# A change to a kernel

A Trainium2 kernel in raw Bass. Each change is traced through the code before it is run; then its result is given, and at the end why.

## The inputs

From the reference program:

~~~python
D_MODEL = 1024
BATCH = 1
SEQ = 512
DEPTH = 1
N_MEM = 256
D_MIX = D_MODEL
POOL_WIDTH = D_MIX // 2
POOL_WINDOWS = (2, 4, 8, 16)
POOL_GROUPS = len(POOL_WINDOWS)
POOL_GROUP_DIM = POOL_WIDTH // POOL_GROUPS
SGU_WIDTH = D_MIX - POOL_WIDTH
SGU_HEADS = 4
SGU_HEAD_DIM = SGU_WIDTH // SGU_HEADS
CHUNK = 128
D_IN_PROJ = POOL_WIDTH + 2 * SGU_WIDTH
XATTN_HEADS = 4
XATTN_HEAD_DIM = D_MODEL // XATTN_HEADS
D_FF = 2816
CONV_WIDTH = 3
EPS = 1e-6
ATTN_HEADS = 8
HEAD_DIM = 64
ATTN_WIDTH = ATTN_HEADS * HEAD_DIM
CONV_WIDTH_2 = D_MODEL - ATTN_WIDTH
CONV_KERNEL = 31
FFN_KERNEL = 3
BLOCK_Q = 128
IN_WIDTH = 3 * ATTN_WIDTH + 2 * CONV_WIDTH_2
_drawn_inputs = setup_inputs
def setup_inputs(seed=0):
    out = dict(first_inputs(seed))
    for name, value in second_inputs(seed + 1).items():
        if name != "x":
            out[name + "_2"] = value
    return out
def setup_inputs(seed=0):
    import zlib
    import numpy as np
    out = dict(_drawn_inputs(seed))
    spreads = {}
    factors = {'sgu_g': 3.735,
     'sgu_b': 2.856,
     'norm_xattn_g': 8.0,
     'mem_norm_g': 7.955,
     'conv_b': 4.377,
     'norm1_g_2': 5.606,
     'q_norm_g_2': 8.0,
     'k_norm_g_2': 8.0,
     'conv_dw_b_2': 8.0,
     'conv_ln_g_2': 24.484,
     'conv_ln_b_2': 47.431,
     'norm2_g_2': 5.4,
     'ffn_dw_b_2': 31.167,
     'norm_ffn_g': 3.893}
    for name, (base, spread) in spreads.items():
        noise = np.random.default_rng([zlib.crc32(name.encode()), seed]).standard_normal(out[name].shape)
        drawn = base * np.exp(spread * noise) if base else spread * noise
        out[name] = __import__('jax').numpy.asarray(drawn.astype(out[name].dtype))
    for name, factor in factors.items():
        out[name] = (out[name] * factor).astype(out[name].dtype)
    return out
~~~

## The kernel

This version passes the check below. Parts that the changes do not touch are left out, as marked.

~~~python
from contextlib import ExitStack
import concourse.bass as bass
import numpy as np
from concourse import mybir
F32 = mybir.dt.float32
F32R = mybir.dt.float32r
ACT = mybir.ActivationFunctionType
ALU = mybir.AluOpType
AX = mybir.AxisListType
P = 128
D = 1024
DT = D // P
SEQ = 512
ST = SEQ // P
MEM = 256
# ... lines 16 to 23 left out
HD = 64
TAPS = 31
FFN_CHUNKS = (8, 8, 6)
BLK = 8 * P
RING = 4
AUX = 4
# ... lines 30 to 34 left out
X_SUM_BANK = 6
# ... lines 36 to 42 left out
X_SCORES = (6, 4)
X_VALUES = 2
FAR_BELOW = -1e30
INV = (0, 1, 2, 3)
# ... lines 47 to 54 left out
FFN_BLOCKS = 2 * FT + DT * len(FFN_CHUNKS)
# ... lines 56 to 60 left out
BLOCKS = FFN2 + FFN_BLOCKS
USE_LAG = 4
# ... lines 63 to 72 left out
NORM_MIX, NORM_MEM, NORM_XATTN, NORM_FFN, NORM_ONE, NORM_FINAL, NORM_TWO = range(7)
TILE0 = {NORM_MIX: 0, NORM_MEM: 8, NORM_XATTN: 16, NORM_FFN: 24, NORM_ONE: 32, NORM_TWO: 40}
SQ0 = {NORM_MIX: 0, NORM_MEM: 8, NORM_XATTN: 16, NORM_FFN: 24, NORM_ONE: 32, NORM_TWO: 40}
# ... lines 76 to 97 left out
def build(nc, a_mem, a_x, a_cols, a_mats, a_corr, a_w, a_out):
    ctx = ExitStack()
    with ctx:
# ... lines 101 to 105 left out
        w_hi = sb("w_hi", [P, RING, BLK], F32R)
        w_lo = sb("w_lo", [P, RING, BLK], F32R)
        h = sb("h", [P, DT, SEQ])
        xg_hi = sb("xg_hi", [P, DT, SEQ], F32R)
        xg_lo = sb("xg_lo", [P, DT, SEQ], F32R)
        with nc.sbuf_tensor("y_free", [P, 2, DT * SEQ], F32) as y_free:
            pass
        y_hi = sb("y_hi", [P, DT, SEQ], F32R)
        y_lo = sb("y_lo", [P, DT, SEQ], F32R)
# ... lines 115 to 117 left out
        memg_hi = y_hi[:, 4:8, :].rearrange("p a (b t) -> p (a b) t", b=2)
        memg_lo = y_lo[:, 4:8, :].rearrange("p a (b t) -> p (a b) t", b=2)
# ... lines 120 to 138 left out
        def x_value_part(half, hd, m, d):
            at = (hd % 2) * 2 * P + d * P
            return half[:, 4 + 2 * (hd // 2) + m, at:at + P]
        def x_probs_t(half, hd, m):
            return (y_hi, y_lo)[half][:, 2 + m, :] if hd < 2 else (xg_hi, xg_lo)[half][:, m, :]
# ... lines 144 to 185 left out
        ps = ctx.enter_context(nc.psum_tensor("ps", [P, 8, SEQ], F32))
# ... lines 187 to 190 left out
        loaded_first, first_hi, loaded_gains = sem("loaded_first"), sem("first_hi"), sem("loaded_gains")
        loaded_cols, loaded_mats = sem("loaded_cols"), sem("loaded_mats")
        w_loaded = [sem(f"w_loaded{s}") for s in range(RING)]
        w_hi_ready, w_lo_half, w_lo_ready = sem("w_hi_ready"), sem("w_lo_half"), sem("w_lo_ready")
        blocks_done, banks_freed = sem("blocks_done"), sem("banks_freed")
        consts0, consts, rounded, gain_ready = sem("consts0"), sem("consts"), sem("rounded"), sem("gain_ready")
        vstep = sem("vstep")
        tile_hi, tile_lo = sem("tile_hi"), sem("tile_lo")
# ... lines 199 to 220 left out
        final_done = sem("final_done")
        stored = sem("stored")
        TILES = ((0, 0, 512), (1, 0, 384), (2, 0, 256), (1, 384, 128))
        AT = (0, 512, 1024, 896)
        STICKS = 6
        SCANS = (3, 2, 0, 1)
        def stick_of(hd):
            n = hd % STICKS
            return stick_slab[:, n, :] if n < 3 else stick_last if n == 3 else y_free[:, n - 4, 4 * SEQ:4 * SEQ + STICK]
        def backwards(ap):
            return bass.AP(ap.tensor, ap.offset + ap.shape[1] - 1, [ap.ap[0], (-1, ap.shape[1])])
        def z_of(hd):
            return ps[:, 3 * (hd % 2):3 * (hd % 2) + 3, :].rearrange("p a t -> p (a t)")[:, 0:STICK]
        QK_BANK = (4, 5, 6, 7, 6, 7, 6, 7)
        VALUE_BANK = (6, 6, 6, 0)
        LN_BANK = 6
        OUT2_FIRST_BANK = 7
        ln_total = squares[:, 0:SEQ]
        CONV_BANK = (6, 7)
        mem_bc = final_bc[:, 0:MEM]
        def out_bank(first, m):
            return OUT2_FIRST_BANK if first + m == WOUT2 else m % RING
        def x_loaded(m):
            return loaded_x[m if m < 2 else 1 + m // 2]
        def conv_acc(i):
            return ps[:, CONV_BANK[i], :] if i < 2 else conv[:, i, :]
        Y_MIX, Y_X, Y_F1, Y_MIX2, Y_F2 = 0, 8, 16, 16 + FT, 24 + FT
        block = ctx.enter_context(nc.Block())
        @block.sync
        def _(sp):
            sp.dma_start(w_raw[:, 0, 0:SEQ], a_w[0][:, 0:SEQ]).then_inc(loaded_first, 16)
            sp.dma_start(h[:, 0, :], a_x[:, 0, :]).then_inc(loaded_x[0], 16)
            sp.dma_start(w_raw[:, 0, SEQ:BLK], a_w[0][:, SEQ:BLK]).then_inc(w_loaded[0], 16)
            sp.dma_start(h[:, 1, :], a_x[:, 1, :]).then_inc(loaded_x[1], 16)
            for b in range(1, RING):
                sp.dma_start(w_raw[:, b, :], a_w[b]).then_inc(w_loaded[b], 16)
                sp.dma_start(h[:, 2 * b:2 * b + 2, :], a_x[:, 2 * b:2 * b + 2, :]).then_inc(loaded_x[b + 1], 16)
            sp.dma_start(mem[:, 0:4, :], a_mem[:, 0:4, :]).then_inc(loaded_mem0, 16)
            sp.dma_start(mem[:, 4:8, :], a_mem[:, 4:8, :]).then_inc(loaded_mem1, 16)
            for b in range(RING, 2 * RING):
                sp.wait_ge(w_lo_ready, b + 1 - RING)
                sp.dma_start(w_raw[:, b - RING, :], a_w[b]).then_inc(w_loaded[b - RING], 16)
            sp.dma_start(mats, a_mats).then_inc(loaded_mats, 16)
            sp.dma_start(corr[:], a_corr).then_inc(loaded_mats, 16)
            def weights(region):
                for first, end, width in region:
                    with sp.Fori(0, (end - first) // RING) as i:
                        for s in range(RING):
                            sp.wait_ge(w_lo_ready, i * RING + (first + s + 1 - RING))
                            sp.dma_start(w_raw[:, s, 0:width], a_w[i * RING + (first + s)][:, 0:width]).then_inc(w_loaded[s], 16)
            weights(((2 * RING, FFN1 + FFN_BLOCKS - DT, BLK), (FFN1 + FFN_BLOCKS - DT, GLU, FFN_CHUNKS[-1] * P),
                     (GLU, QK + RING, BLK)))
            for s in range(RING):
                if s == 2:
                    sp.wait_ge(v2_ready, ST)
                    sp.wait_ge(v2_first, 1)
                    sp.dma_start(v2_before[1:113, :, :], v2[0:112, :, :]).then_inc(v2_shifted, 16)
                    sp.dma_start(v2_before[113:P, :, :], v2[112:P - 1, :, :]).then_inc(v2_shifted, 16)
                    sp.dma_start(v2_before[0:1, 1:ST, :], v2[P - 1:P, 0:ST - 1, :]).then_inc(v2_shifted, 16)
                sp.wait_ge(w_lo_ready, QK + s + 1)
# ... lines 281 to 290 stand in the diff
                pool.wait_ge(w_hi_ready, b + 1)
                for half, done in ((slice(0, BLK // 2), w_lo_half), (slice(BLK // 2, BLK), w_lo_ready)):
                    nc.gpsimd.tensor_tensor(w_lo[:, s, half], w_raw[:, s, half], w_hi[:, s, half].bitcast(F32),
                                            ALU.subtract).then_inc(done, 1)
            def weights_lo_for(first, n):
                n = min(n, BLOCKS - RING - first)
                if n > 0:
                    with pool.Fori(0, n // RING) as i:
                        for s in range(RING):
                            pool.wait_ge(blocks_done, i * RING + (first + s + 1))
                            weights_lo(i * RING + (first + s + RING), s)
            def rstd(n, sizes=ST, at=0):
                pool.wait_ge(var_ready, n + 1)
                nc.gpsimd.tensor_tensor(rcol[:, n, 0:sizes], var[:, at:at + sizes], minus_half[:, 0:sizes],
# ... lines 305 to 318 left out
            pool.wait_ge(w_lo_ready, 1)
            for b in range(1, RING):
                weights_lo(b, b)
            def weights_lo_next(b):
                pool.wait_ge(blocks_done, b + 1)
                weights_lo(b + RING, b % RING)
            weights_lo_next(0)
            rstd(NORM_MIX)
# ... lines 327 to 358 left out
            for i in range(1, 4):
# ... lines 360 to 362 left out
                nc.gpsimd.tensor_tensor(ln_total, conv[:, 0, :] if i == 1 else ln_total, conv[:, i, :],
                                        ALU.add).then_inc(ln_added if i < 3 else ln_total_ready, 1)
# ... lines 365 to 368 left out
        def _(act):
            act.dma_start(cols[:, 0:GAINS], a_cols[:, 0:GAINS]).then_inc(loaded_gains, 16)
            def weights_hi(b, s, use):
                if b >= RING:
                    act.wait_ge(blocks_done, b + 1 - RING)
                act.wait_ge(w_loaded[s], 16 * (use + 1))
                nc.scalar.activation(w_hi[:, s, :], w_raw[:, s, :], ACT.Copy).then_inc(w_hi_ready, 1)
            def weights_hi_for(b):
                b += RING
                if b < BLOCKS:
                    weights_hi(b, b % RING, b // RING)
            def weights_hi_loop(i, first, s):
                act.wait_ge(blocks_done, i * RING + (first + s + 1))
                act.wait_ge(w_loaded[s], i * 16 + 16 * (first // RING + 2))
                nc.scalar.activation(w_hi[:, s, :], w_raw[:, s, :], ACT.Copy).then_inc(w_hi_ready, 1)
            def weights_hi_run(first, n):
                n = min(n, BLOCKS - RING - first)
                if n > 0:
                    with act.Fori(0, n // RING) as i:
# ... lines 388 to 393 left out
            def split_gain(dst, src, gain):
                nc.scalar.activation(dst, src, ACT.Copy, scale=gain).then_inc(tile_hi, 1)
            def residual(first, norm, gain):
                for m in range(DT):
# ... lines 398 to 400 left out
                    split_gain(xg_hi[:, m, :], new, gain(m))
                    act.wait_ge(copied, R0[norm] + m + 1)
                    square(h[:, m, :], 1.0, SQ0[norm] + m)
                    weights_hi_for(first + m)
            def ffn(first, both):
# ... lines 406 to 409 left out
                for first_b, n, pair0, down in ffn_plan(first):
                    with act.Fori(0, n // 2) as i:
                        for j in range(2):
# ... lines 413 to 419 left out
                            act.wait_ge(banks_freed, i * RING + (first_b + s + 1 - USE_LAG))
                            nc.scalar.activation(acc[:, s, :], acc[:, s, :], ACT.Silu).then_inc(f_silu, 1)
                            act.wait_ge(f_prod, pair + (f0 + 1))
                            nc.scalar.activation(y_hi[:, bass.ds(i * 2 + j, 1), :].rearrange("p a t -> p (a t)"),
                                                 prod[:, j, :], ACT.Copy).then_inc(y_hi_ready, 1)
                            weights_hi_loop(i, first_b, s + 1)
                    if down != ffn_plan(first)[-1][3] or not both:
                        weights_hi_run(down, DT)
            def x_hi(m):
                act.wait_ge(x_loaded(m), 16)
                split_gain(xg_hi[:, m, :], h[:, m, :], col("norm_mix_g", m))
            def x_square(m):
                square(h[:, m, :], 1.0, SQ0[NORM_MIX] + m)
            act.wait_ge(loaded_first, 16)
            nc.scalar.activation(w_hi[:, 0, 0:SEQ], w_raw[:, 0, 0:SEQ], ACT.Copy).then_inc(first_hi, 1)
            act.wait_ge(loaded_gains, 16)
# ... lines 436 to 443 stand in the diff
                for m in (2 * b, 2 * b + 1):
                    x_hi(m)
                    x_square(m)
            act.dma_start(cols[:, GAINS:], a_cols[:, GAINS:]).then_inc(loaded_cols, 16)
            for m in range(DT):
                if m in (0, 4):
                    act.wait_ge((loaded_mem0, loaded_mem1)[m // 4], 16)
                split_gain(memg_hi[:, m, :], mem[:, m, :], col("mem_norm_g", m))
                square(mem[:, m, :], 1.0, SQ0[NORM_MEM] + m)
                if m in (1, 4, 7):
                    weights_hi_for(m // 3)
            nc.scalar.preload_act_table_set("gelu_and_others")
            weights_hi_for(3)
            for t in range(ST):
# ... lines 458 to 467 left out
            for t in range(4):
                act.wait_ge(banks_freed, INU_FREED[t])
                nc.scalar.activation(u[:, t, :], u[:, t, :], ACT.Gelu).then_inc(u_gelu, 1)
                weights_hi_for(INU[t])
                if t == 0:
                    for g in range(4):
                        act.wait_ge(pool_done, g + 1)
                        nc.scalar.activation(y_hi[:, g, :], ps[:, AUX + g, :], ACT.Copy,
# ... lines 476 to 479 left out
            act.wait_ge(blocks_done, WOUT)
            for g in range(4):
                act.wait_ge(sgu_prod, g + 1)
                nc.scalar.activation(y_hi[:, 4 + g, :], u[:, g, :], ACT.Copy).then_inc(y_hi_ready, 1)
# ... lines 484 to 492 left out
            def x_values_hi(pair):
                act.wait_ge(blocks_done, WQ)
                for m in range(MT):
                    nc.scalar.activation(y_hi[:, 4 + 2 * pair + m, :], v1[:, m, pair * SEQ:(pair + 1) * SEQ],
# ... lines 497 to 510 left out
            def x_result(hd):
                for d in range(2):
                    act.wait_ge(x_out, 2 * hd + (2 if hd % 2 else d + 1))
                    nc.scalar.activation(y_hi[:, 2 * hd + d, :], ps[:, X_VALUES + d, :], ACT.Copy).then_inc(y_hi_ready, 1)
# ... lines 515 to 544 left out
            for i in range(4):
                weights_hi_for(GLU + 2 * i)
                act.wait_ge(banks_freed, GLU + 2 * i + 1 - USE_LAG)
                nc.scalar.activation(k2[:, i, :], k2[:, i, :], ACT.Sigmoid).then_inc(glu_sig, 1)
                weights_hi_for(GLU + 2 * i + 1)
                act.wait_ge(banks_freed, GLU + 2 * i + 2 - USE_LAG)
# ... lines 551 to 556 left out
            act.wait_ge(blocks_done, V2 + 4)
# ... lines 558 to 581 left out
            def qk_squares_of(t):
                act.wait_ge(banks_freed, QK + t + 1 - USE_LAG)
# ... lines 584 to 589 left out
            def pair_values_hi(j):
                act.wait_ge(s_out, j + 1)
                nc.scalar.activation(y_hi[:, j, :], ps[:, VALUE_BANK[j], :], ACT.Copy).then_inc(y_hi_ready, 1)
# ... lines 593 to 657 left out
            for i in range(4):
# ... lines 659 to 662 left out
                nc.scalar.activation(y_hi[:, 4 + i, :], conv[:, i, :], ACT.Copy).then_inc(y_hi_ready, 1)
# ... lines 664 to 666 left out
        def _(dve):
            own = Count()
            def multiply_by_rstd(out, b, bank, width=SEQ, by=rstd_bc):
                dve.wait_ge(blocks_done, b + 1)
                return nc.vector.tensor_tensor(out, ps[:, bank, 0:width], by[:, 0:width], ALU.mult)
            def add_squares(n, which, first, width=SEQ):
# ... lines 673 to 676 left out
                else:
                    dve.wait_ge(sq_added, n)
                    nc.vector.tensor_tensor(dst, dst, sq[:, n % 2, 0:width], ALU.add).then_inc(sq_added, 1)
            def add_squares_in_bank(n, bank, which, m, width=SEQ):
                dve.wait_ge(sq_ready, n + 1)
                total, square_in = ps[:, bank, 0:width], sq[:, n % 2, 0:width]
                out = ssq[:, which, 0:width] if m == DT - 1 else total
                if m == 0:
                    nc.vector.tensor_copy(out, square_in).then_inc(sq_added, 1)
                else:
                    dve.wait_ge(sq_added, n)
                    nc.vector.tensor_tensor(out, total, square_in, ALU.add).then_inc(sq_added, 1)
            def split_gain_lo(n, dst, src, gain, hi, done=tile_lo):
                dve.wait_ge(tile_hi, n + 1)
# ... lines 691 to 695 left out
            def variance(n, count, sizes=ST):
                dve.wait_ge(sums_ready, n + 1 if n <= NORM_ONE else n)
                nc.vector.tensor_scalar(var[:, 0:sizes], ps[:, AUX, 0:sizes], 1.0 / count, EPS * EPS if n == NORM_ONE else EPS,
                                        ALU.mult, ALU.add).then_inc(var_ready, 1)
# ... lines 700 to 705 left out
            def residual_squares(norm, m):
                n = SQ0[norm] + m
# ... lines 708 to 710 left out
                for kind in kinds:
# ... lines 712 to 716 left out
                    else:
                        dve.wait_ge(done, m if kind != kinds[-1] else n)
                        nc.vector.scalar_tensor_tensor(out=out, in0=square_in, scalar=weight, in1=total, op0=ALU.mult,
                                                       op1=ALU.add).then_inc(done, 1)
            def residual(first, norm, gain):
                for m in range(DT):
                    new = ps[:, out_bank(first, m), :]
                    dve.wait_ge(blocks_done, first + m + 1)
                    if norm == NORM_TWO:
                        nc.vector.scalar_tensor_tensor(out=new, in0=h[:, m, :], scalar=col("final_norm_g", m), in1=new,
                                                       op0=ALU.mult, op1=ALU.add).then_inc(summed, 1)
                    else:
                        nc.vector.tensor_tensor(new, new, h[:, m, :], ALU.add).then_inc(summed, 1)
                    if m > 0:
                        residual_squares(norm, m - 1)
                    split_gain_lo(TILE0[norm] + m, xg_lo[:, m, :], new, gain(m), xg_hi[:, m, :], banks_freed)
                residual_squares(norm, DT - 1)
            def ffn(first, both):
                w, n_w = ("conv_w", 2 * FT) if both else ("ffn_dw_w_2", FT)
                f0, y0, s0, c0 = (0, Y_F1, 0, 0) if both else (FT, Y_F2, 2 * FT, 2 * FT)
                for first_b, n, pair0, down in ffn_plan(first):
                    with dve.Fori(0, n // 2) as i:
                        own.enter(i, 4 if both else 2)
                        for j in range(2):
# ... lines 741 to 745 left out
                            for v in convolved:
                                dve.wait_ge(f_base, (pair * 2 if both else pair) + (c0 + v + 1))
                                nc.vector.scalar_tensor_tensor(out=acc[:, s + v, 1:], in0=ps[:, s + v, 0:SEQ - 1],
                                                               scalar=col(w, pair + (n_w + v * FT)),
                                                               in1=acc[:, s + v, 1:], op0=ALU.mult, op1=ALU.add).then_inc(vstep, 1)
                                own.tick()
                            for v in convolved:
                                dve.wait_ge(vstep, own.now() - (convolved[-1] - v))
                                nc.vector.scalar_tensor_tensor(out=acc[:, s + v, 2:], in0=ps[:, s + v, 0:SEQ - 2],
                                                               scalar=col(w, pair + v * FT),
                                                               in1=acc[:, s + v, 2:], op0=ALU.mult, op1=ALU.add).then_inc(banks_freed, 1)
                            dve.wait_ge(f_silu, pair + (f0 + 1))
                            if both:
                                dve.wait_ge(banks_freed, b + (2 - USE_LAG))
                                nc.vector.tensor_tensor(prod[:, j, :], acc[:, s, :], acc[:, s + 1, :], ALU.mult).then_inc(f_prod, 1)
                            else:
# ... lines 762 to 764 left out
                                nc.vector.memset(tiny[:, 3, 0:1], 0.0).then_inc(banks_freed, 1)
                            y = y_lo[:, bass.ds(i * 2 + j, 1), :].rearrange("p a t -> p (a t)")
                            yh = y_hi[:, bass.ds(i * 2 + j, 1), :].rearrange("p a t -> p (a t)")
# ... lines 768 to 770 left out
                    if down != ffn_plan(first)[-1][3]:
                        for m in range(DT):
                            dve.wait_ge(blocks_done, down + m + 1)
                            nc.vector.tensor_tensor(h[:, m, :], ps[:, m % RING, :], h[:, m, :], ALU.add).then_inc(banks_freed, 1)
            nc.vector.memset(slab[:, 16 * SEQ:16 * SEQ + 6 * WP].rearrange("p (m t) -> p m t", t=WP)[:, :, 0:PAD], 0.0).then_inc(vstep, 1)
            own.tick()
            dve.wait_ge(first_hi, 1)
            nc.vector.tensor_tensor(w_lo[:, 0, 0:SEQ], w_raw[:, 0, 0:SEQ], w_hi[:, 0, 0:SEQ].bitcast(F32),
                                    ALU.subtract).then_inc(w_lo_half, 1)
            dve.wait_ge(loaded_gains, 16)
            for m in range(DT):
                dve.wait_ge(x_loaded(m), 16)
                split_gain_lo(TILE0[NORM_MIX] + m, xg_lo[:, m, :], h[:, m, :], col("norm_mix_g", m), xg_hi[:, m, :])
                if m == 0:
# ... lines 785 to 791 stand in the diff
                    dve.wait_ge((loaded_mem0, loaded_mem1)[m // 4], 16)
                split_gain_lo(TILE0[NORM_MEM] + m, memg_lo[:, m, :], mem[:, m, :], col("mem_norm_g", m), memg_hi[:, m, :])
                add_squares_in_bank(SQ0[NORM_MEM] + m, MEM_SUM_BANK, 0, m, MEM)
            dve.wait_ge(rcol_ready, NORM_MIX + 1)
            dve.wait_ge(blocks_done, INV[-1] + 1)
            for t in range(ST):
                nc.vector.tensor_scalar(vtok[:, t, :], ps[:, t, :], rcol[:, NORM_MIX, t:t + 1], None,
                                        ALU.mult).then_inc(v_scaled, 1)
            dve.wait_ge(v_scaled, ST)
            for t in range(ST):
                nc.vector.memset(tiny[:, 3, t:t + 1], 0.0).then_inc(banks_freed, 1)
            variance(NORM_MEM, D, MT)
            for t in range(ST):
                dve.wait_ge(v_gelu, t + 1)
# ... lines 806 to 812 left out
            for t in range(ST):
                nc.vector.tensor_scalar(tiny[:, 1, t:t + 1], bna[:, t, 1:2], EPS, None, ALU.add).then_inc(v_var, 1)
            spread(NORM_MIX)
            def mem_key(m):
                multiply_by_rstd(k1[:, m, :], MEMK[m], MEMK_BANKS[m], MEM, mem_bc).then_inc(banks_freed, 1)
            def mem_value(side):
                dve.wait_ge(blocks_done, MEMV[side][-1] + 1)
                for t in range(MT):
                    nc.vector.tensor_scalar(v1[:, t, side * SEQ:(side + 1) * SEQ], ps[:, MEMV_BANK + t, :],
                                            rcol[:, NORM_MEM, t:t + 1], None, ALU.mult).then_inc(banks_freed, 1)
            def pool_input(g):
                multiply_by_rstd(pp[:, g, PAD:], INP[g], INP_BANKS[g]).then_inc(banks_freed, 1)
            def pool_windows(g):
                dve.wait_ge(banks_freed, INP_FREED[g])
                src, step, at = pp[:, g, :], 1, 0
                while step < POOL_WINDOWS[g]:
                    dst = win[:, at, :]
                    nc.vector.tensor_tensor(dst[:, step:], src[:, step:], src[:, 0:WP - step], ALU.add).then_inc(vstep, 1)
# ... lines 831 to 857 left out
            nc.vector.tensor_scalar(square_12[:], square_12[:], EPS, None, ALU.add).then_inc(gain_ready, 1)
# ... lines 859 to 873 left out
            def sgu_input(t):
                multiply_by_rstd(u[:, t, :], INU[t], INU_BANKS[t]).then_inc(banks_freed, 1)
            sgu_input(0)
            for g in range(4):
                dve.wait_ge(y_hi_ready, Y_MIX + g + 1)
                nc.vector.scalar_tensor_tensor(out=y_lo[:, g, :], in0=ps[:, AUX + g, :], scalar=col("pool_scale", g),
                                               in1=y_hi[:, g, :].bitcast(F32), op0=ALU.mult,
# ... lines 881 to 883 left out
            def sgu_bias(g):
                dve.wait_ge(z_done, g + 1)
                z = ps[:, AUX + g, :].rearrange("p (c t) -> p c t", t=P)
                nc.vector.tensor_tensor(z, z, sgu_b[:, g:g + 1, :].broadcast_to([P, ST, P]), ALU.add).then_inc(sgu_bias_in, 1)
# ... lines 888 to 891 left out
            def sgu_lo(g):
                dve.wait_ge(sgu_prod, g + 1)
                split_lo(y_lo[:, 4 + g, :], u[:, g, :], y_hi[:, 4 + g, :], Y_MIX + 4 + g)
# ... lines 895 to 927 left out
            def x_lo(hd):
                for d in range(2):
                    t = 2 * hd + d
                    split_lo(y_lo[:, t, :], ps[:, X_VALUES + d, :], y_hi[:, t, :], Y_X + t)
# ... lines 932 to 934 left out
            def x_query_lo(m):
                dve.wait_ge(x_q_hi, m + 1)
                nc.vector.tensor_tensor(q1_lo[:, m, :], ps[:, m if m < 4 else m % 2, :], q1_hi[:, m, :].bitcast(F32),
                                        ALU.subtract).then_inc(banks_freed, 1)
# ... lines 939 to 943 left out
            def x_values_lo(pair):
                for m in range(MT):
                    dve.wait_ge(x_v_hi, 2 * pair + m + 1)
                    t = 4 + 2 * pair + m
                    nc.vector.tensor_tensor(y_lo[:, t, :], v1[:, m, pair * SEQ:(pair + 1) * SEQ], y_hi[:, t, :].bitcast(F32),
# ... lines 949 to 979 left out
            nc.vector.tensor_scalar(var[:, ST:2 * ST], ps[:, AUX, ST:2 * ST], 1.0 / D, EPS, ALU.mult, ALU.add).then_inc(var_ready, 1)
# ... lines 981 to 987 left out
            def conv_taps(n):
                for _ in range(n):
# ... lines 990 to 994 left out
                    nc.vector.scalar_tensor_tensor(out=conv_acc(i)[:, j:], in0=conv_in[:, i, 0:SEQ - j],
                                                   scalar=col("conv_dw_w_2", (TAPS - 1 - j) * 4 + i),
                                                   in1=conv_acc(i)[:, j:], op0=ALU.mult, op1=ALU.add).then_inc(ln_sum, 1)
                    last_tap[i] = taps_done.tick()
            for i in range(4):
                bank = (2 * i + 1) % RING
                multiply_by_rstd(k2[:, i, :], GLU + 2 * i, (2 * i) % RING).then_inc(banks_freed, 1)
# ... lines 1002 to 1004 left out
                dve.wait_ge(blocks_done, GLU + 2 * i + 2)
                dve.wait_ge(glu_gate, i + 1)
                nc.vector.tensor_tensor(conv_in[:, i, :], ps[:, bank, :], k2[:, i, :], ALU.mult).then_inc(banks_freed, 1)
# ... lines 1008 to 1013 left out
            def s_scan(hd):
                dve.wait_ge(s_parts, 2 * hd + 2)
                for t in SCANS:
                    bank, at, n = TILES[ST - 1 - t]
                    c = slice(bank * SEQ + at, bank * SEQ + at + n)
                    stick = backwards(stick_of(hd)[:, c])
                    nc.vector.tensor_tensor_scan(stick, stick, backwards(z_of(hd)[:, c]), 0.0, ALU.mult,
                                                 ALU.add).then_inc(s_summed, 1)
            def qk_input(t):
                multiply_by_rstd((q2, k2)[t % 2][:, t // 2, :], QK + t, QK_BANK[t]).then_inc(banks_freed, 1)
            def ln_centre():
                dve.wait_ge(ln_sums, 1)
                for i in range(4):
                    nc.vector.scalar_tensor_tensor(out=conv[:, i, :], in0=ps[:, LN_BANK, :], scalar=1.0 / SEQ, in1=conv[:, i, :],
                                                   op0=ALU.mult, op1=ALU.add).then_inc(ln_xc, 1)
# ... lines 1029 to 1032 left out
            def ln_square_total():
                for i in range(1, 4):
# ... lines 1035 to 1037 left out
                    nc.vector.tensor_tensor(ln_total, conv_in[:, 0, :] if i == 1 else ln_total, conv_in[:, i, :],
                                            ALU.add).then_inc(ln_added if i < 3 else ln_total_ready, 1)
# ... lines 1040 to 1043 left out
            def pair_values_lo(j):
                split_lo(y_lo[:, j, :], ps[:, VALUE_BANK[j], :], y_hi[:, j, :], Y_MIX2 + j)
            dve.wait_ge(v2_ready, ST)
            for t in range(ST):
                nc.vector.memset(tiny[:, 3, t:t + 1], 0.0).then_inc(banks_freed, 1)
# ... lines 1049 to 1084 left out
            conv_taps(len(tap_order))
            s_scan(6)
            pair_values_lo(2)
            s_scan(7)
            ln_centre()
            ln_square_total()
            assert not tap_order
            pair_values_lo(3)
            ln_apply()
            for i in range(4):
                split_lo(y_lo[:, 4 + i, :], conv[:, i, :], y_hi[:, 4 + i, :], Y_MIX2 + 4 + i)
            dve.wait_ge(final_done, DT)
            residual(WOUT2, NORM_TWO, lambda m: col("norm2_g_2", m))
            variance(NORM_TWO, D)
# ... lines 1099 to 1107 stand in the diff
                pe.matmul(out, w[0], x[0], start=first, stop=False)
                pe.matmul(out, w[0], x[1], start=False, stop=False)
                return pe.matmul(out, w[1], x[0], start=False, stop=last)
            def features(b, use, s, x, kt=8, width=SEQ, ready=None, bank=None, behind=RING, order=None,
                         begin=True, end=True, freed=0):
                bank = s if bank is None else bank
                order = order or range(kt)
                if begin:
                    pe.wait_ge(w_lo_half, b + 1)
                if freed:
                    pe.wait_ge(banks_freed, freed)
                elif begin and behind and (not isinstance(use, int) or use >= RING):
                    pe.wait_ge(banks_freed, use + 1 - behind)
                for n, k in enumerate(order):
                    if k >= DT // 2 and (n == 0 or order[n - 1] < DT // 2):
                        pe.wait_ge(w_lo_ready, b + 1)
                    if ready is not None:
                        pe.wait_ge(*ready(k))
                    c = slice(k * P, (k + 1) * P)
                    mm = three(ps[:, bank, 0:width], (w_hi[:, s, c], w_lo[:, s, c]),
                               (x[0][:, k, 0:width], x[1][:, k, 0:width]), begin and n == 0, end and n == len(order) - 1)
                if end:
                    mm.then_inc(blocks_done, 1)
            def tokens_part(b, part, x, nt, bank0):
                s = b % RING
# ... lines 1133 to 1145 stand in the diff
                    for kk in range(2):
                        pe.wait_ge((w_lo_half, w_lo_ready)[kk], first + s + 1)
                        k = 2 * s + kk
                        if ready is not None:
                            pe.wait_ge(*ready(k))
                        c = slice(kk * SEQ, (kk + 1) * SEQ)
                        for t in range(nt):
                            tok = slice(t * P, (t + 1) * P)
                            out = ps[:, bank0 + t, :]
                            if k == 0:
                                pe.wait_ge(banks_freed, use + 1 - RING + t)
                            pe.matmul(out, x[0][:, k, tok], w_hi[:, s, c], start=k == 0, stop=False)
                            pe.matmul(out, x[1][:, k, tok], w_hi[:, s, c], start=False, stop=False)
                            mm = pe.matmul(out, x[0][:, k, tok], w_lo[:, s, c], start=False, stop=k == DT - 1)
                    mm.then_inc(blocks_done, 1)
            def square_sums(added, sizes=ST, which=(0,)):
                pe.wait_ge(sq_added, added)
                for i, w in enumerate(which):
                    for t in range(sizes):
                        mm = pe.matmul(ps[:, AUX, i * ST + t:i * ST + t + 1], ssq[:, w, t * P:(t + 1) * P], ones[:],
                                       start=True, stop=True)
                mm.then_inc(sums_ready, 1)
            def spread_rstd(n, sizes=ST):
# ... lines 1169 to 1171 left out
                for t in range(sizes):
                    mm = pe.transpose(ps[:, AUX + 1, t * P:(t + 1) * P], rcol[:, n, t:t + 1].broadcast_to([P, P]), ident[:])
                mm.then_inc(spread_ready, 1)
            def tile_ready(norm):
                return lambda k: (tile_lo, TILE0[norm] + k + 1)
            def residual_ready(first):
                return lambda k: (banks_freed, first + k + 1 - USE_LAG)
            def y_ready(y0):
                return lambda k: (y_lo_ready, y0 + k + 1)
            xg, yy = (xg_hi, xg_lo), (y_hi, y_lo)
            pe.wait_ge(consts0, 8)
            for _ in range(10):
                pe.matmul(ps[:, AUX, 0:P], neg_ones[:], neg_ones[:], start=True, stop=True)
            def pool_input(g, freed):
                features(INP[g], 0, INP[g] % RING, xg, bank=INP_BANKS[g], behind=0, freed=freed)
            def mem_key(m, freed):
                features(MEMK[m], 0, MEMK[m] % RING, (memg_hi, memg_lo), width=MEM, bank=MEMK_BANKS[m], behind=0, freed=freed,
                         ready=tile_ready(NORM_MEM) if m == 0 else None)
            def mem_value(side, part):
                if part == 0:
                    pe.wait_ge(banks_freed, (MEMK_FREED[7], MEMV_FREED[0])[side])
                tokens_part(MEMV[side][part], part, (memg_hi, memg_lo), MT, MEMV_BANK)
# ... lines 1194 to 1200 stand in the diff
            pool_input(0, 0)
            spread_rstd(NORM_MIX)
            square_sums(SQ0[NORM_MEM] + 8, MT)
            mem_key(0, 0)
            mem_key(1, INV_FREED)
            spread_rstd(NORM_MEM, MT)
            pool_input(1, 0)
            mem_key(2, 0)
            mem_key(3, 0)
            pool_input(2, INP_FREED[0])
            mem_key(4, MEMK_FREED[0])
            mem_key(5, MEMK_FREED[1])
            pool_input(3, INP_FREED[1])
            mem_key(6, MEMK_FREED[2])
# ... lines 1215 to 1224 left out
            for hd in range(4):
                pe.wait_ge(y_lo_ready, Y_MIX + hd + 1)
                for c in range(ST):
                    mm = pe.matmul(ps[:, AUX + hd, c * P:(c + 1) * P], vtok[:, c, hd * P:(hd + 1) * P], sgu_w[:, hd, :],
                                   start=True, stop=True)
                mm.then_inc(z_done, 1)
# ... lines 1231 to 1238 left out
            for ks in (range(4), range(4, 8)):
                for m in range(3):
                    features(WOUT + m, WOUT + m - USE_LAG, m % RING, yy, ready=y_ready(Y_MIX), order=ks,
                             begin=ks[0] == 0, end=ks[0] == 4)
            for m in range(3, DT):
                features(WOUT + m, WOUT + m - USE_LAG, m % RING, yy)
            def x_scores_of(hd):
                pe.wait_ge(banks_freed, WQ + 2 * hd + 2 - USE_LAG)
# ... lines 1247 to 1250 left out
                for t in range(ST):
                    for d in range(2):
                        tok, m = slice(t * P, (t + 1) * P), 2 * hd + d
                        mm = three(ps[:, X_SCORES[hd % 2] + t // 2, (t % 2) * MEM:(t % 2 + 1) * MEM],
                                   (q1_hi[:, m, tok], q1_lo[:, m, tok]), (k1_hi[:, m, :], k1_lo[:, m, :]), d == 0, d == 1)
                    if t % 2:
                        mm.then_inc(x_scores, 1)
            def x_turn(hd):
                if hd == 0:
                    pe.wait_ge(banks_freed, WQ + 4 - USE_LAG)
# ... lines 1261 to 1263 left out
                for m in range(MT):
                    for t in range(ST):
                        mm = pe.transpose(ps[:, X_VALUES + m, t * P:(t + 1) * P], probs[:, hd % 2, t, m * P:(m + 1) * P], ident[:])
                    mm.then_inc(x_turned, 1)
            def x_values(hd):
# ... lines 1269 to 1271 left out
                for d in range(2):
                    for m in range(MT):
                        mm = three(ps[:, X_VALUES + d, :], (x_value_part(y_hi, hd, m, d), x_value_part(y_lo, hd, m, d)),
                                   (x_probs_t(0, hd, m), x_probs_t(1, hd, m)), m == 0, m == MT - 1)
                    mm.then_inc(x_out, 1)
            def output(m, ks, begin=False, end=False):
                features(WO + m, WO + m - USE_LAG, m % RING, yy, ready=y_ready(Y_X), order=ks, begin=begin, end=end,
                         behind=2 if m < 2 else RING)
            def query(m, ready=None):
                features(WQ + m, WQ + m - USE_LAG, m % RING, xg, ready=ready, bank=m if m < 4 else m % 2,
                         behind=4 if m < 6 else 2)
            query(0, residual_ready(WOUT))
            square_sums(SQ0[NORM_XATTN] + 8)
# ... lines 1285 to 1297 left out
            x_values(1)
            query(7)
            x_turn(2)
            output(0, (0, 1), begin=True)
            x_scores_of(3)
            x_values(2)
            output(0, (2, 3))
            output(1, (0, 1), begin=True)
            x_turn(3)
            output(1, (2, 3))
            x_values(3)
            output(0, (4, 5))
            output(1, (4, 5))
            output(0, (6, 7), end=True)
# ... lines 1312 to 1317 stand in the diff
                    if pair0 == 0:
                        start = 1
                        for s in range(RING):
                            features(first_b + s, first_b + s - USE_LAG, s, xg, ready=residual_ready(before) if s == 0 else None)
                            if s == 0:
                                square_sums(SQ0[norm] + 8)
                            if s == 1:
                                spread_rstd(norm)
                    with pe.Fori(start, n // 2) as i:
                        for s in range(RING):
                            features(i * RING + (first_b + s), i * RING + (first_b + s - USE_LAG), s, xg)
                    for ks in (range(n - 2), range(n - 2, n)):
                        for s in range(3):
                            features(down + s, down + s - USE_LAG, s, yy, ready=y_ready(y0 + pair0), order=ks,
# ... lines 1332 to 1340 stand in the diff
            features(GLU + 1, GLU + 1 - USE_LAG, 1, xg)
            spread_rstd(NORM_ONE)
            features(GLU + 2, GLU + 2 - USE_LAG, 2, xg)
            spread_rstd(NORM_FINAL)
            for b in range(GLU + 3, V2):
                features(b, b - USE_LAG, b % RING, xg)
            tokens(V2, V2 - USE_LAG, xg, ST, 0)
            def qk_sum(t):
                pe.wait_ge(qk_square, t + 1)
                pe.matmul(ps[:, QK_BANK[t], :], pair_ones[:], sq[:, t % 2, :], start=True, stop=True).then_inc(qk_sums, 1)
            def qk_block(t, ks=range(DT)):
                if ks[0] == 0:
                    if t < 2:
                        pe.wait_ge(banks_freed, V2 - USE_LAG)
# ... lines 1355 to 1360 left out
                features(QK + t, 0, t % RING, xg, bank=QK_BANK[t], behind=0, order=ks, begin=ks[0] == 0, end=ks[-1] == DT - 1)
            def pair_scores(j):
                heads = (2 * j, 2 * j + 1)
                pe.wait_ge(qk_ready, 2 * j + 2)
                if j == 0:
                    pe.wait_ge(banks_freed, QK - USE_LAG)
# ... lines 1367 to 1369 left out
                for t in (3, 2, 0, 1):
                    bank, at, n = TILES[ST - 1 - t]
                    for hd in heads:
                        r = slice(HD * (hd % 2), HD * (hd % 2) + HD)
# ... lines 1374 to 1383 left out
            def s_turn(hd):
# ... lines 1385 to 1402 left out
                mm = turn(3, 2)
                mm.then_inc(s_turned, 1)
            def pair_values(j):
# ... lines 1406 to 1411 left out
                for tile in range(ST):
                    for hd in (2 * j, 2 * j + 1):
                        r = slice(HD * (hd % 2), HD * (hd % 2) + HD)
                        pe.wait_ge(s_att, hd + 1)
                        mm = pe.matmul(ps[r, VALUE_BANK[j], tile * P:], v2[:, tile, hd * HD:(hd + 1) * HD],
                                       stick_of(hd)[:, AT[tile]:AT[tile] + TILES[tile][2]], start=tile == 0, stop=tile == ST - 1,
                                       skip_group_check=True)
                mm.then_inc(s_out, 1)
# ... lines 1420 to 1423 left out
            def output2(m, ks, begin=False, end=False):
                features(WOUT2 + m, WOUT2 + m - USE_LAG, m % RING, yy, ready=y_ready(Y_MIX2), order=ks, begin=begin, end=end,
# ... lines 1426 to 1478 left out
            for m in range(RING, DT):
                features(WOUT2 + m, WOUT2 + m - USE_LAG, m % RING, yy)
# ... lines 1481 to 1486 left out
def _ffn_blocks(up, down):
    ups = _feature_blocks(up)
    out, pair = [], 0
    for n in FFN_CHUNKS:
        out.append(np.stack([ups[pair:pair + n], ups[FT + pair:FT + pair + n]], 1).reshape(2 * n, P, BLK))
        part = _feature_blocks(down[pair * P:(pair + n) * P])
        out.append(np.pad(part, ((0, 0), (0, 0), (0, BLK - n * P))))
        pair += n
    return out
def kernel(**inputs):
# ... lines 1497 to 1518 left out
    for at, blocks in ((INV, _token_blocks(w_in[:, 1024:1536])), (INP, _feature_blocks(w_in[:, 0:512])),
# ... lines 1520 to 1531 left out
    assert w.shape == (BLOCKS, P, BLK), w.shape
# ... lines 1533 to 1545 left out
~~~

## The check

Each version is built for the chip and then run in the instruction-level simulator with its race detector on. The run must end, and the outputs must be finite and agree with the reference within bounds. A version can fail by a data race, a semaphore race, a deadlock, NaN or inf, wrong values, a read of memory that it has not written, or a refusal by the build. The simulator fills memory that was never written with NaN and refuses most reads of bytes that still belong to an earlier tile. The race detector takes semaphore waits and drains, with what follows from them, as order. Queue order serves between TensorE's matmuls and transposes, except in the row-tile case below; on another engine it does not order a compute instruction's write after an earlier compute instruction's read, whatever the distance. It also counts as data races, when nothing orders them, two engines on one PSUM bank and 32-partition quadrant, reads included; two matmuls from different row tiles of one tiling mode into one bank and quadrant; and two Pool instructions in which different Q7 cores both read or both write the same 16 partitions, the cores being counted from each operand's start partition. A wait on an engine's compute instruction covers its earlier compute instructions. Most reads of SBUF or PSUM bytes last written under another tensor's name are refused, padding included.

## Change 1, to the kernel above

~~~diff
--- before.py
+++ after.py
@@ -281,10 +281,14 @@
                 sp.dma_start(w_raw[:, s, :], a_w[QK + RING + s]).then_inc(w_loaded[s], 16)
             weights(((WOUT2, BLOCKS - DT, BLK), (BLOCKS - DT, BLOCKS, FFN_CHUNKS[-1] * P)))
             last_down = ffn_plan(FFN2)[-1][3]
-            for m in range(DT):
+            for m in range(DT - 1):
                 sp.wait_ge(banks_freed, last_down + m + 1 - USE_LAG)
                 sp.dma_start(a_out[:, m, :], h[:, m, :]).then_inc(stored, 16)
-            sp.wait_ge(stored, 16 * DT)
+            for half in range(2):
+                t = slice(half * SEQ // 2, (half + 1) * SEQ // 2)
+                sp.wait_ge(banks_freed, BLOCKS + half - USE_LAG)
+                sp.dma_start(a_out[:, DT - 1, t], h[:, DT - 1, t]).then_inc(stored, 16)
+            sp.wait_ge(stored, 16 * (DT + 1))
         @block.gpsimd
         def _(pool):
             def weights_lo(b, s):
@@ -436,8 +440,8 @@
             x_hi(0)
             act.wait_ge(w_loaded[0], 16)
             nc.scalar.activation(w_hi[:, 0, SEQ:BLK], w_raw[:, 0, SEQ:BLK], ACT.Copy).then_inc(w_hi_ready, 1)
+            x_hi(1)
             x_square(0)
-            x_hi(1)
             x_square(1)
             for b in range(1, RING):
                 weights_hi(b, b, 0)
@@ -785,7 +789,9 @@
                     dve.wait_ge(w_hi_ready, 1)
                     nc.vector.tensor_tensor(w_lo[:, 0, SEQ:BLK], w_raw[:, 0, SEQ:BLK], w_hi[:, 0, SEQ:BLK].bitcast(F32),
                                             ALU.subtract).then_inc(w_lo_ready, 1)
-                add_squares_in_bank(SQ0[NORM_MIX] + m, X_SUM_BANK, 1, m)
+                else:
+                    add_squares_in_bank(SQ0[NORM_MIX] + m - 1, X_SUM_BANK, 1, m - 1)
+            add_squares_in_bank(SQ0[NORM_MIX] + DT - 1, X_SUM_BANK, 1, DT - 1)
             variance(NORM_MIX, D)
             for m in range(DT):
                 if m in (0, 4):
@@ -1099,9 +1105,13 @@
             spread(NORM_TWO)
             ffn(FFN2, False)
             down = ffn_plan(FFN2)[-1][3]
-            for m in range(DT):
+            for m in range(DT - 1):
                 dve.wait_ge(blocks_done, down + m + 1)
                 nc.vector.tensor_tensor(h[:, m, :], ps[:, m % RING, :], h[:, m, :], ALU.add).then_inc(banks_freed, 1)
+            for half in range(2):
+                t = slice(half * SEQ // 2, (half + 1) * SEQ // 2)
+                dve.wait_ge(blocks_done, BLOCKS + half)
+                nc.vector.tensor_tensor(h[:, DT - 1, t], ps[:, (DT - 1) % RING, t], h[:, DT - 1, t], ALU.add).then_inc(banks_freed, 1)
         @block.tensor
         def _(pe):
             def three(out, w, x, first, last):
@@ -1133,13 +1143,29 @@
                 for kk in range(2):
                     k = 2 * part + kk
                     pe.wait_ge((w_lo_half, w_lo_ready)[kk], b + 1)
-                    if b < RING:
-                        pe.wait_ge(*tile_ready(NORM_MIX)(k))
                     c = slice(kk * SEQ, (kk + 1) * SEQ)
                     for t in range(nt):
                         tok = slice(t * P, (t + 1) * P)
                         mm = three(ps[:, bank0 + t, :], (x[0][:, k, tok], x[1][:, k, tok]), (w_hi[:, s, c], w_lo[:, s, c]),
                                    k == 0, k == DT - 1)
+                mm.then_inc(blocks_done, 1)
+            def first_tokens_part(b):
+                for kk in range(2):
+                    k = 2 * b + kk
+                    c = slice(kk * SEQ, (kk + 1) * SEQ)
+                    if b == 0 and kk == 0:
+                        pe.wait_ge(first_hi, 1)
+                    else:
+                        pe.wait_ge(w_hi_ready, b + 1)
+                    pe.wait_ge(tile_hi, TILE0[NORM_MIX] + k + 1)
+                    for t in range(ST):
+                        pe.matmul(ps[:, t, :], xg_hi[:, k, t * P:(t + 1) * P], w_hi[:, b, c], start=k == 0, stop=False)
+                    pe.wait_ge((w_lo_half, w_lo_ready)[kk], b + 1)
+                    for t in range(ST):
+                        pe.matmul(ps[:, t, :], xg_hi[:, k, t * P:(t + 1) * P], w_lo[:, b, c], start=False, stop=False)
+                    pe.wait_ge(*tile_ready(NORM_MIX)(k))
+                    for t in range(ST):
+                        mm = pe.matmul(ps[:, t, :], xg_lo[:, k, t * P:(t + 1) * P], w_hi[:, b, c], start=False, stop=k == DT - 1)
                 mm.then_inc(blocks_done, 1)
             def tokens(first, use, x, nt, bank0, ready=None):
                 for s in range(4):
@@ -1194,7 +1220,7 @@
             def sgu_input(t, freed):
                 features(INU[t], 0, INU[t] % RING, xg, bank=INU_BANKS[t], behind=0, freed=freed)
             for part in range(4):
-                tokens_part(INV[part], part, xg, ST, 0)
+                first_tokens_part(part)
                 if part == 2:
                     square_sums(SQ0[NORM_MIX] + 8, which=(1,))
             pe.wait_ge(consts, 5)
@@ -1312,6 +1338,16 @@
             output(1, (6, 7), end=True)
             for m in range(2, DT):
                 features(WO + m, WO + m - USE_LAG, m % RING, yy)
+            def last_output(n):
+                b, s = BLOCKS - 1, (BLOCKS - 1) % RING
+                pe.wait_ge(w_lo_ready, b + 1)
+                pe.wait_ge(banks_freed, b - USE_LAG + 1 - RING)
+                for half in range(2):
+                    t = slice(half * SEQ // 2, (half + 1) * SEQ // 2)
+                    for k in range(n):
+                        c = slice(k * P, (k + 1) * P)
+                        mm = three(ps[:, s, t], (w_hi[:, s, c], w_lo[:, s, c]), (y_hi[:, k, t], y_lo[:, k, t]), k == 0, k == n - 1)
+                    mm.then_inc(blocks_done, 1)
             def ffn(first, norm, y0, before):
                 for first_b, n, pair0, down in ffn_plan(first):
                     start = 0
@@ -1332,9 +1368,14 @@
                                      begin=ks[0] == 0, end=ks[0] != 0)
                     for s in range(3, RING):
                         features(down + s, down + s - USE_LAG, s, yy, kt=n)
-                    with pe.Fori(1, DT // RING) as i:
-                        for s in range(RING):
-                            features(i * RING + (down + s), i * RING + (down + s - USE_LAG), s, yy, kt=n)
+                    if down + DT < BLOCKS:
+                        with pe.Fori(1, DT // RING) as i:
+                            for s in range(RING):
+                                features(i * RING + (down + s), i * RING + (down + s - USE_LAG), s, yy, kt=n)
+                    else:
+                        for s in range(RING - 1):
+                            features(down + RING + s, down + RING + s - USE_LAG, s, yy, kt=n)
+                        last_output(n)
             ffn(FFN1, NORM_FFN, Y_F1, WO)
             features(GLU, GLU - USE_LAG, 0, xg, ready=residual_ready(ffn_plan(FFN1)[-1][3]))
             square_sums(SQ0[NORM_ONE] + 8, which=(0, 1))
~~~

### Trace

1. The hunks, in order.
 - sync tail: seven stores of `h`, then two half stores of tile 7. It waits on `banks_freed`, and `stored` totals 16 * 9.
 - act head: `x_hi(1)` moves before `x_square(0)` (`tile_hi`, `sq`).
 - dve head: the square additions lag one tile (`sq`, bank 6, `ssq`, `sq_added`).
 - dve tail: the tile 7 addition splits into two column halves (`ps` bank 3, `h`, `blocks_done`, `banks_freed`).
 - pe `tokens_part`: loses its tile wait, and `first_tokens_part` is new (banks 0 to 3, `first_hi`, `w_hi_ready`, `tile_hi`).
 - pe INV loop: calls the new function.
 - pe `last_output`: new, two halves in one bank.
 - pe ffn: the last down group is unrolled and ends in `last_output`.

2. Sync tail. `last_down + DT` equals `BLOCKS`, as the `weights` regions and `_ffn_blocks` have it. The old m = 7 wait was `last_down + 8 - 4 = BLOCKS - 4`. The new waits are BLOCKS - 4 for half 0 and BLOCKS - 3 for half 1. DVE gives one increment per addition: m = 6 brings BLOCKS - 5, half 0 brings BLOCKS - 4, half 1 brings BLOCKS - 3. The slices are 0:256 and 256:512. Seven plus two stores give 9 * 16 = 16 * (DT + 1). The counts agree.

3. Act head against the lagged additions: can ACT and DVE wait on each other? The body of `square` is left out. `sq[:, n % 2]` has two slots, so square n needs addition n - 2.
 - First trips: ACT issues x_hi(0), x_hi(1), x_square(0), x_square(1). DVE at m = 0 splits tile 0 and writes the `w_lo` half, and at m = 1 waits `tile_hi` 2, then adds square 0.
 - x_square(2) needs addition 0, which needs `tile_hi` 2 and `sq_ready` 1, already given. x_square(3) needs addition 1, done at m = 2 after `tile_hi` 3, which x_hi(2) gives before it.
 - Last: x_square(7) needs addition 5, done at m = 6 after `tile_hi` 7, given by x_hi(6).
 - Addition 7 follows the loop. Additions run 0, 1, ..., 7 once each, each waiting `sq_ready` n + 1 and `sq_added` n.
 No cycle on the printed lines.

4. `w_lo` at m = 0. The `if m == 0:` branch still waits `w_hi_ready` 1 and increments `w_lo_ready`; Pool waits `w_lo_ready` 1 before blocks 1 to 3. That order stands, and the `else` changes nothing in it.

5. `first_tokens_part`: is every operand written before its read?
 - b = 0, kk = 0: `first_hi` 1 covers `w_hi[:, 0, 0:SEQ]`; `tile_hi` 1 covers `xg_hi` tile 0; `w_lo_half` 1 covers the low half; `tile_ready(NORM_MIX)(0)` is `tile_lo` 1.
 - b = 0, kk = 1: `w_hi_ready` 1 covers columns 512:1024; `tile_hi` 2, `w_lo_ready` 1, `tile_lo` 2.
 - b = 2: `w_hi_ready` 3, k = 4 and 5, `tile_hi` 5 and 6.
 - b = 3, kk = 1: `w_hi_ready` 4, `tile_hi` 8, `w_lo_ready` 4, `tile_lo` 8.
 Each wait precedes its readers.

6. Accumulation there. The four banks 0 to 3 each see `start` once, at k = 0 in the first pass, and `stop` at k = 7 in the last pass. The Trainium skill (PSUM) says a first matmul clears bits only in its own bank and quadrants, so the interleaving over banks keeps the sums. All three products hi·hi, hi·lo and lo·hi appear. One `blocks_done` increment per b, as before.

7. `square_sums` after part 2 waits `sq_added` 8. That comes from DVE after its loop, which needs `tile_hi` 8 and ACT's `weights_hi(3, 3, 0)`; none of those first four blocks waits on `blocks_done`. It closes without a cycle. The later callers of `tokens_part` shown are the memory values, with b outside the first four blocks, so the removed wait was never theirs.

8. `last_output(n)`, n = 6. The slot is `s = (BLOCKS - 1) % RING`; the down group is RING-aligned, since the features calls use slot s for block down + s, so s = 3. It waits `w_lo_ready` BLOCKS, covering both halves of the block. `banks_freed` is waited to b - 4 + 1 - 4 = BLOCKS - 8, which is what features with use = b - 4 and behind = 4 gives: the addition of block down + 3 out of bank 3. The `y` tiles were awaited by block `down` on the same queue. Slices of width 256 fit the bank, and the operands are the same dtypes as before.

9. Count of `blocks_done`. Blocks through BLOCKS - 2 give BLOCKS - 1. Half 0 gives BLOCKS, half 1 gives BLOCKS + 1. DVE waits `BLOCKS + half`, so each addition starts after its own matmuls. The values half 0 reads are final, and the later `start=True` of half 1 clears bits, not data.

10. Do the two halves touch one bank at once? PE issues, with no wait inside `for half in range(2)`, eighteen matmuls into `ps[:, 3, 0:256]`, the increment, then eighteen into `ps[:, 3, 256:512]`. DVE, once `blocks_done` is BLOCKS, runs `tensor_tensor(h[:, 7, 0:256], ps[:, 3, 0:256], ...)`. A bank is 512 fp32 columns, so both ranges lie in bank 3, on all four quadrants. The columns are disjoint, yet the Trainium skill (PSUM) says that a TensorE write and a VectorE read of one bank and quadrant collide even at disjoint columns, and the check counts this too.

11. Is there an order between them? The half 1 matmuls wait on nothing after half 0, so the DVE read is not before them. DVE's half 0 wait is BLOCKS, which only the half 0 matmul meets; the half 1 increment comes afterwards, so those matmuls are not before the read. The pair is unordered in both directions. In time, half 1's eighteen matmuls follow at once, while DVE starts its read on the half 0 signal.

12. Other remains. DVE's half 1 addition waits BLOCKS + 1 and is clean. The unrolled `range(RING - 1)` covers blocks down + 4 to down + 6 with the same waits as the loop had. `down + DT < BLOCKS` is false only for the last group, so the other groups keep their loop.

13. Weighing: the head reorder and the counts hold. The tail leaves a TensorE write and a VectorE read in bank 3 with nothing ordering them on every schedule. No earlier fault was found, so the forecast is a PSUM bank conflict reported as a data race at the last block.

Verdict before the run: it fails with a data race (chance of passing: 3 in 100).

### Result

The version failed with a data race.

~~~text
PsumBankConflict: PSUM bank conflict (core 0): DVE READ(ps) and the earlier PE WRITE(ps) both use PSUM bank 3, partitions 0-31, and nothing orders them: the earlier instruction is PE instruction #5446 and engine DVE is only synchronized with PE instructions through #5428.
Prior Instruction I-9546 :  PE Matmult out=[dt.float32@ps_set+1792:[[4096, 128], [1, 256]]] in=[dt.float32r@y_hi_set+2816:[[4096, 128], [1, 256]], dt.float32r@w_lo_set+3712:[[4096, 128], [1, 128]]] start_tensor_calc=False stop_tensor_calc=True tile_size=(128, 128) tile_position=(0, 0)  update:S[blocks_done]++1
Current Instruction I-4361 : DVE TensorTensor wait:S[blocks_done]>=216 out=[dt.float32@h_set+3584:[[4096, 128], [1, 256]]] in=[dt.float32@ps_set+1536:[[4096, 128], [1, 256]], dt.float32@h_set+3584:[[4096, 128], [1, 256]]] op=AluOpType.add  update:S[banks_freed]++1
~~~

## Trying a fix

Steps 10 and 11 found this fault. DVE's half 0 read (`ps` +1536, `blocks_done` 216) meets PE #5446, the last half 1 matmul (+1792), eighteen past #5428, both in bank 3. A repair needs a second bank; `OUT2_FIRST_BANK` is idle then.

~~~diff
--- before.py
+++ after.py
@@ -1112,5 +1112,6 @@
                 t = slice(half * SEQ // 2, (half + 1) * SEQ // 2)
                 dve.wait_ge(blocks_done, BLOCKS + half)
-                nc.vector.tensor_tensor(h[:, DT - 1, t], ps[:, (DT - 1) % RING, t], h[:, DT - 1, t], ALU.add).then_inc(banks_freed, 1)
+                nc.vector.tensor_tensor(h[:, DT - 1, t], ps[:, ((DT - 1) % RING, OUT2_FIRST_BANK)[half], t], h[:, DT - 1, t],
+                                        ALU.add).then_inc(banks_freed, 1)
         @block.tensor
         def _(pe):
@@ -1347,5 +1348,6 @@
                     for k in range(n):
                         c = slice(k * P, (k + 1) * P)
-                        mm = three(ps[:, s, t], (w_hi[:, s, c], w_lo[:, s, c]), (y_hi[:, k, t], y_lo[:, k, t]), k == 0, k == n - 1)
+                        mm = three(ps[:, (s, OUT2_FIRST_BANK)[half], t], (w_hi[:, s, c], w_lo[:, s, c]),
+                                   (y_hi[:, k, t], y_lo[:, k, t]), k == 0, k == n - 1)
                     mm.then_inc(blocks_done, 1)
             def ffn(first, norm, y0, before):
~~~

Half 1 now goes to bank 7 while DVE reads bank 3, so the unordered pair shares no bank, and no count moves. The risk is an earlier user of bank 7. Its last printed use is block `WOUT2`; PE's `banks_freed` wait covers the DVE reads, and `w_lo_ready`, through `w_hi_ready`, covers the ACT ones. A use of bank 7 in the left-out FFN lines is unlikely. A pass is expected. Chance of passing: 92 in 100.

The patched version passed the check.

The run confirms that with half 1 in bank 7 no race is reported and the values hold; the patched version was not run on a chip. The fault is cured, with the overlap and every part of the change kept, for one more bank. "A repair needs a second bank" is too strong: a PE wait on `banks_freed` `BLOCKS - 4` before half 1 would also order the pair, but give up the overlap. That bank 7 is idle then rested partly on left-out lines.

## Why change 1 failed

The deciding rule, in the Trainium skill's PSUM page and in the check, is that two engines on one bank and quadrant, with nothing ordering them, conflict even at disjoint columns. Before the change, all matmuls of the last block came before its single addition, so `blocks_done` ordered the pair.

A chip would likely be harmed, if the two accesses overlap in time: the same page measures this kind of overlap as `PSUM_COLLISION`, with colliding reads mostly returning wrong data. This kernel on a chip: not run.

The trace in hindsight. The forecast before the first run was right. Steps 10 and 11 decided it, and they hold.

Step 3 rests on the left-out body of `square` for its claim that square n needs addition n - 2. Step 7 leans on that too.

The patched version keeps the early `x_hi(1)`, the lagged additions, `first_tokens_part`, the split stores and the unrolled last group. Its pass bears out, for the simulator, the counts and orders of steps 2 to 9 and 12 together; no run tested one hunk alone. A half 1 `start=True` in the bank of half 0, which step 9 allowed for, is no longer in it. Bank 3's reuse, closed in step 8 by the `banks_freed` wait, stands there as well.

To carry over. When one matmul output is split so that another engine can drain the first part early, check which bank the next part's matmuls write: accesses to disjoint columns of one PSUM bank and quadrant can still collide unless the two engines' accesses are ordered.
